# A change to a kernel

A Trainium2 kernel in Tile for eight cores. Each change is traced through the code before it is run; then its result is given, and at the end why.

## The inputs

From the reference program:

~~~python
D_MODEL = 1024
BATCH = 1
SEQ = 1024
DEPTH = 1
CHUNK = 64
SGU_BLOCK = 128
SGU_WIDTH = D_MODEL
SGU_GROUPS = 8
SGU_GROUP_DIM = SGU_WIDTH // SGU_GROUPS
RWKV_HEAD = 64
RWKV_WIDTH = D_MODEL
RWKV_HEADS = RWKV_WIDTH // RWKV_HEAD
DECAY_LORA = max(32, int(round(1.8 * D_MODEL ** 0.5 / 32)) * 32)
ICLR_LORA = max(32, int(round(1.8 * D_MODEL ** 0.5 / 32)) * 32)
GATE_LORA = max(32, int(round(0.6 * D_MODEL ** 0.8 / 32)) * 32)
D_FF = int(round(8 * D_MODEL / 3 / 128)) * 128
CONV_WIDTH = 3
LN_EPS = 1e-5
GN_EPS = 64e-5
ALPHA = (2.0 * DEPTH) ** 0.25
BETA = (8.0 * DEPTH) ** -0.25
SHIFT_W = 3 * RWKV_WIDTH + DECAY_LORA + ICLR_LORA + GATE_LORA
IN_COLS = 2 * SGU_WIDTH + SHIFT_W + 2 * D_MODEL
IN_SPLITS = [SGU_WIDTH, 2 * SGU_WIDTH, 2 * SGU_WIDTH + SHIFT_W]
RWKV_SPLITS = [RWKV_WIDTH, 2 * RWKV_WIDTH, 3 * RWKV_WIDTH, 3 * RWKV_WIDTH + DECAY_LORA,
               3 * RWKV_WIDTH + DECAY_LORA + ICLR_LORA]
_first_inputs = setup_float32
~~~

The reference program's inputs, by name, type and shape, before any split over the cores:

~~~text
x: bfloat16 [1, 1024, 1024]
ln_in_g: bfloat16 [1024]
ln_in_b: bfloat16 [1024]
w_in: bfloat16 [1, 1024, 7456]
b_gate: bfloat16 [1, 2048]
mu_shift: bfloat16 [1, 3360]
sgu_ln_g: bfloat16 [1, 1024]
sgu_ln_b: bfloat16 [1, 1024]
w_s: bfloat16 [1, 8, 128, 128]
b_s: bfloat16 [1, 8, 128]
w0: bfloat16 [1, 1024]
w2: bfloat16 [1, 64, 1024]
a0: bfloat16 [1, 1024]
a2: bfloat16 [1, 64, 1024]
g2: bfloat16 [1, 160, 1024]
k_k: bfloat16 [1, 1024]
k_a: bfloat16 [1, 1024]
r_k: bfloat16 [1, 16, 64]
lnx_g: bfloat16 [1, 1024]
lnx_b: bfloat16 [1, 1024]
w_o: bfloat16 [1, 1024, 1024]
ln1_g: bfloat16 [1, 1024]
ln1_b: bfloat16 [1, 1024]
w_up: bfloat16 [1, 1024, 5376]
conv_w: bfloat16 [1, 3, 2688]
conv_b: bfloat16 [1, 2688]
w_down: bfloat16 [1, 2688, 1024]
ln2_g: bfloat16 [1, 1024]
ln2_b: bfloat16 [1, 1024]
~~~

## The kernel

This version passes the check below. Parts that the changes do not touch are left out, as marked.

~~~python
import numpy as np
import ml_dtypes
from concourse import mybir
import concourse.bass as bass
F32 = mybir.dt.float32
BF = mybir.dt.bfloat16
AF = mybir.ActivationFunctionType
ALU = mybir.AluOpType
ALPHA = 2.0 ** 0.25
LN_EPS = 1e-5
GN_EPS = 64e-5
CDEC = 0.6065306597126334
ALL8 = ("core_a", "core_b", "hbm")
NF = 21
DFF = 2688
def input_shard_spec():
    s = {k: (None, ALL8) for k in ("sgu_ln_g", "sgu_ln_b", "w0", "a0", "k_k", "k_a", "lnx_g", "lnx_b")}
    s.update({k: (None, None, ALL8) for k in ("w2", "a2", "g2")})
    s["w_s"] = (None, ALL8, None, None)
    s["b_s"] = (None, ALL8, None)
    s["r_k"] = (None, ALL8, None)
    return s
# ... lines 23 to 38 left out
def kernel(tc, ins, outs):
    nc = tc.nc
    out = outs[0]
    V, A, G, P, S = nc.vector, nc.scalar, nc.gpsimd, nc.tensor, nc.sync
    groups = [list(range(8))]
    pid_s = S.partition_id()
    def load(o, i):
        return S.dma_start(out=o, in_=i if isinstance(i, bass.AP) else i[tuple(slice(None) for _ in i.shape)])
    import contextlib
    es = contextlib.ExitStack()
    with es:
        cst = es.enter_context(tc.sbuf_pool(name="cst", bufs=1))
        pj = es.enter_context(tc.psum_pool(name="pj", bufs=3))
        pr = es.enter_context(tc.psum_pool(name="pr", bufs=3))
        pz = es.enter_context(tc.psum_pool(name="pz", bufs=2))
        late = es.enter_context(tc.sbuf_pool(name="late", bufs=1))
        ph1 = contextlib.ExitStack()
        wts = ph1.enter_context(tc.sbuf_pool(name="wts", bufs=1))
        per = ph1.enter_context(tc.sbuf_pool(name="per", bufs=1))
        tmp = ph1.enter_context(tc.sbuf_pool(name="tmp", bufs=2))
        def PJ(dt=F32, shape=(128, 512)):
            return pj.tile(list(shape), dt, name="pjt", tag="pj")
        def PR(dt=F32, shape=(128, 512)):
            return pr.tile(list(shape), dt, name="prt", tag="pr")
        def PZ(shape=(128, 64)):
            return pz.tile(list(shape), F32, name="pzt", tag="pz")
        x2 = ins["x"][0]
        xall = [tmp.tile([128, 1024], BF, name="xb", tag="big", bufs=12) for _ in range(8)]
        pA = cst.tile([128, 128], BF, name="pA")
        pB = cst.tile([128, 128], BF, name="pB")
        pC = cst.tile([128, 128], BF, name="pC")
        pD = cst.tile([128, 128], BF, name="pD")
        for t in (pA, pD, pC, pB):
            V.memset(t[:], 0.0)
        ident = cst.tile([128, 128], BF, name="ident")
        G.memset(ident[:], 0.0)
        G.affine_select(out=ident[:], in_=ident[:], pattern=[[1, 128]], compare_op=ALU.not_equal, fill=1.0, base=0, channel_multiplier=-1)
        nhalf = cst.tile([128, 16], F32, name="nhalf")
        G.memset(nhalf[:], -0.5)
        ones1 = cst.tile([128, 128], BF, name="ones1")
        G.memset(ones1[:], 1.0)
        wi = ins["w_in"][0].rearrange("(k p) c -> p k c", p=128)
        wp = {}
        def load_w(nm, base):
            t = wts.tile([128, 8, 128], BF, name="w_" + nm)
            load(t[:], wi[:, :, bass.ds(pid_s * 128 + base, 128)])
            wp[nm] = t
        def xload(b):
            load(xall[b][:], x2[b * 128:(b + 1) * 128, :])
# ... lines 88 to 101 left out
        wlora = wts.tile([128, 8, 288], BF, name="wlora")
        LOFF = 2048 + 3072
# ... lines 104 to 106 left out
        tab = cst.tile([128, 1024], BF, name="tab")
        load(tab[:], nc.inline_tensor(_tables(), name="tabs"))
        w2p = cst.tile([128, 128], BF, name="w2p")
        a2p = cst.tile([128, 128], BF, name="a2p")
        w0r = cst.tile([1, 128], BF, name="w0r")
# ... lines 112 to 120 left out
        g2a = cst.tile([128, 128], BF, name="g2a")
        g2b = cst.tile([32, 128], BF, name="g2b")
# ... lines 123 to 131 left out
        wsr = cst.tile([128, 128], BF, name="wsr")
        load(wsr[:], ins["w_s"][0, 0])
        sgb = cst.tile([128, 128], BF, name="sgb")
        load(sgb[:], ins["sgu_ln_b"][:, :].broadcast_to([128, 128]))
        bsr = cst.tile([1, 128], BF, name="bsr")
# ... lines 137 to 139 left out
        xo = per.tile([128, 1024], BF, name="xo")
        load(xo[:], x2[bass.ds(pid_s * 128, 128), :])
        lnb0 = per.tile([128, 2, 1024], BF, name="lnb0")
        def load_bc(dst, nm):
            src = ins[nm].rearrange("(o c) -> o c", o=1) if len(ins[nm].shape) == 1 else ins[nm][:, :]
            load(dst, src.broadcast_to([128, 1024]))
        load_bc(lnb0[:, 0, :], "ln_in_g")
        load_bc(lnb0[:, 1, :], "ln_in_b")
        wo = late.tile([128, 8, 1024], BF, name="wo")
# ... lines 149 to 152 left out
        FCH = 3
        def load_up(pool, c, hv):
            t = pool.tile([128, 8, FCH * 128], BF, name="wup%d_%d" % (c, hv))
            o = hv * DFF + c * FCH * 128
            for q in range(2):
                load(t[:, q * 4:(q + 1) * 4, :], wur[:, q * 4:(q + 1) * 4, o:o + FCH * 128])
            for j in range(FCH):
                wupt[(hv, c * FCH + j)] = (t, j)
# ... lines 161 to 168 left out
        bone = tab[:, 448:576]
        cmat = tab[:, 576:640]
        moff = tab[:, 640:1024].rearrange("p (l t) -> p l t", l=6)
        pcol = cst.tile([128, 64], F32, name="pcol")
        pcd = cst.tile([128, 16], F32, name="pcd")
        pcb = cst.tile([128, 84], F32, name="pcb")
        dv = cst.tile([128, 16], F32, name="dv")
        C = lambda i: pcol[:, i:i + 1]
        D = lambda i: dv[:, i:i + 1]
        def cols(dst, src, lo, hi):
            ps = PR(BF, (128, 128))
            P.transpose(ps[:], src[:], ident[:])
            V.tensor_copy(dst[:, lo:hi], ps[:, lo:hi])
        def cols_A():
            cols(pcol, pA, 0, 9)
            V.tensor_scalar(dv[:, 0:6], pcol[:, 0:6], -1.0, 1.0, op0=ALU.mult, op1=ALU.add)
            V.tensor_scalar(dv[:, 6:7], C(6), 0.5, None, op0=ALU.mult)
            V.tensor_scalar(dv[:, 7:8], C(8), 0.5, None, op0=ALU.mult)
            V.tensor_scalar(dv[:, 8:9], C(8), -0.5, 1.0, op0=ALU.mult, op1=ALU.add)
        def cols_C():
            cols(pcol, pC, 9, 49)
            V.tensor_scalar(dv[:, 9:11], pcol[:, 12:14], 0.5, None, op0=ALU.mult)
            V.tensor_scalar(dv[:, 11:12], C(14), 0.5, None, op0=ALU.mult)
            cols(pcb, pB, 0, 84)
        xTp = per.tile([128, 8, 1032], BF, name="xTp")
        xT = xTp[:, :, 8:1032]
        V.memset(xTp[:, :, 7:8], 0.0)
        def ln_stats(src, pool, pfx):
            st = pool.tile([128, 2, 6], F32, name=pfx + "st")
            for q in range(2):
                V.bn_stats(st[:, q, :], src[:, q * 512:(q + 1) * 512])
            mv_ = pool.tile([128, 2], F32, name=pfx + "mv")
            V.bn_aggr(mv_[:], st[:].rearrange("p a b -> p (a b)"))
            rs = pool.tile([128, 1], F32, name=pfx + "rs")
            V.tensor_scalar(rs[:], mv_[:, 1:2], LN_EPS, None, op0=ALU.add)
            G.tensor_tensor(rs[:], rs[:], nhalf[:, 0:1], op=ALU.pow)
            return mv_, rs
        def ln_stats_act(src, pool, pfx):
            jk = tmp.tile([128, 1024], BF, name="jk", tag="big", bufs=12)
            mv_ = pool.tile([128, 2], F32, name=pfx + "mv")
            A.activation(jk[:], src, AF.Identity, scale=1.0 / 1024, accum_out=mv_[:, 0:1])
            ng = pool.tile([128, 1], F32, name=pfx + "ng")
            A.activation(ng[:], mv_[:, 0:1], AF.Copy, scale=-1.0)
            A.activation(jk[:], src, AF.Square, bias=ng[:], accum_out=mv_[:, 1:2])
            rs = pool.tile([128, 1], F32, name=pfx + "rs")
            V.tensor_scalar(rs[:], mv_[:, 1:2], 1.0 / 1024, LN_EPS, op0=ALU.mult, op1=ALU.add)
            G.tensor_tensor(rs[:], rs[:], nhalf[:, 0:1], op=ALU.pow)
            return mv_, rs
        ON_ACT = (1, 3, 5)
# ... lines 218 to 233 left out
        T5 = 512
        def proj(w, hf, m=128):
            ps = PJ()
            for k in range(8):
                P.matmul(ps[0:m, :], lhsT=w(k), rhs=xT[:, k, hf * T5:(hf + 1) * T5], start=k == 0, stop=k == 7)
            return ps
        last = {}
        def shift_mix(nm, w, i, hf, m=128):
            ps = proj(w, hf, m)
            o = tmp.tile([128, T5], BF, name="mx_" + nm)
            A.activation(o[0:m, :], ps[0:m, :], AF.Identity, scale=dv[0:m, i:i + 1])
            V.scalar_tensor_tensor(o[0:m, 1:T5], ps[0:m, 0:T5 - 1], pcol[0:m, i:i + 1], o[0:m, 1:T5], op0=ALU.mult, op1=ALU.add)
            if hf == 0:
                lt = per.tile([128, 1], F32, name="lt_" + nm)
                V.tensor_scalar(lt[0:m, :], ps[0:m, T5 - 1:T5], pcol[0:m, i:i + 1], None, op0=ALU.mult)
                last[nm] = lt
            else:
                V.tensor_tensor(o[0:m, 0:1], o[0:m, 0:1], last[nm][0:m, :], op=ALU.add)
            return o
        def c3(t):
            return t.rearrange("p (n t) -> p n t", t=64)
        def blk2(ps, n, lhs, rhs, start=True, stop=True):
            for h in range(2):
                sl = slice(64 * h, 64 * h + 64)
                P.matmul(ps(sl), lhsT=lhs(sl), rhs=rhs(sl), start=start, stop=stop, tile_position=(64 * h, 64 * h))
        Zt = per.tile([128, 17, 64], BF, name="Zt")
        V.memset(Zt[:, 0, :], 0.0)
        sgv = per.tile([128, 8, 128], BF, name="sgv")
        stv = per.tile([128, 8, 6], F32, name="stv")
        mixT = per.tile([128, 1024], BF, name="mixT")
        lo = per.tile([128, 3, 128], BF, name="lo")
        V.memset(lo[:, 2, :], 0.0)
        lg = per.tile([128, 8, 384], BF, name="lg")
        pid_p = P.partition_id()
        def lora_own():
            for j, (c0, m) in enumerate(((0, 128), (128, 128), (256, 32))):
                ps = PJ()
                for k in range(8):
                    P.matmul(ps[0:m, 0:129], lhsT=wlora[:, k, c0:c0 + m], rhs=xTp[:, k, bass.ds(pid_p * 128 + 7, 129)], start=k == 0, stop=k == 7)
                t = tmp.tile([128, 128], BF, name="lt")
                A.activation(t[0:m, :], ps[0:m, 1:129], AF.Identity, scale=dv[0:m, 3 + j:4 + j])
                V.scalar_tensor_tensor(t[0:m, :], ps[0:m, 0:128], pcol[0:m, 3 + j:4 + j], t[0:m, :], op0=ALU.mult, op1=ALU.add)
                if j == 0:
                    A.activation(lo[0:64, 0, :], t[0:64, :], AF.Tanh)
                    V.tensor_copy(lo[64:128, 0, :], t[64:128, :])
                else:
                    A.activation(t[0:m, :], t[0:m, :], AF.Tanh, scale=0.5)
                    V.tensor_scalar(lo[0:m, j, :], t[0:m, :], 0.25, 0.25, op0=ALU.mult, op1=ALU.add)
            with tc.collective(replica_groups=groups, shared_outs=[lg[:]], sems=1) as cc:
                (recv,) = cc.sems
                inc = cc.remote_dma_broadcast_einops(lg[:], lo[:].rearrange("p a b -> p (a b)"), remote_sem=recv, repeat="R p f -> S p R f")
                cc.wait_inc(recv, inc, acquire=[lg[:]])
        def bc_t(ap, n=8, w=64):
            return ap.unsqueeze(1).broadcast_to([128, n, w])
        def bc_n(ap, n=8, w=64):
            return ap.unsqueeze(2).broadcast_to([128, n, w])
        mixed = {}
        def rkv_proj(hf):
            for nm, i in (("k", 1), ("r", 0), ("v", 2)):
                mixed[nm, hf] = shift_mix(nm, lambda k: wp[nm][:, k, :], i, hf)
        def lgs(hf, j, m=128):
            return lg[0:m, hf * 4:(hf + 1) * 4, j * 128:(j + 1) * 128]
        def rwkv_half(hf):
            t0 = hf * T5
            kx, rx, vx = mixed["k", hf], mixed["r", hf], mixed["v", hf]
            psz = PR()
# ... lines 300 to 303 left out
            th = tmp.tile([128, T5], F32, name="th")
            A.activation(th[:], psz[:], AF.Tanh, scale=0.5)
            lw = tmp.tile([128, T5], BF, name="lw", tag="s", bufs=14)
            V.tensor_scalar(lw[:], th[:], 1.0, -0.5 * CDEC, op0=ALU.add, op1=ALU.mult)
            E1 = tmp.tile([128, T5], BF, name="E1")
            E0 = tmp.tile([128, T5], BF, name="E0", tag="s", bufs=14)
            E2 = tmp.tile([128, T5], BF, name="E2")
            PC = tmp.tile([128, 8], F32, name="PC")
# ... lines 312 to 323 left out
            psa = PR()
            P.matmul(psa[:], lhsT=a2p[:], rhs=lgs(hf, 0), start=True, stop=True)
            tha = tmp.tile([128, T5], BF, name="tha", tag="s", bufs=14)
            A.activation(tha[:], psa[:], AF.Tanh, scale=0.5, bias=D(6))
            kr = tmp.tile([128, T5], BF, name="kr", tag="s", bufs=14)
            V.tensor_scalar(kr[:], kx[:], C(7), None, op0=ALU.mult)
            sq = tmp.tile([128, T5], BF, name="sq", tag="s", bufs=14)
            A.activation(sq[:], kr[:], AF.Square)
            pss = PZ()
            for n in range(8):
                blk2(lambda s: pss[s, n:n + 1], n, lambda s: sq[s, n * 64:(n + 1) * 64], lambda s: ones1[s, 0:1])
            gam = tmp.tile([128, 8], F32, name="gam")
            V.tensor_scalar(gam[:], pss[:, 0:8], 1e-24, None, op0=ALU.max)
            V.reciprocal(gam[:], gam[:])
            gn = tmp.tile([128, 8], BF, name="gn")
            V.tensor_scalar(gn[:], gam[:], -1.0, None, op0=ALU.mult)
            mg = tmp.tile([128, 8, 2, 64], BF, name="mg", tag="big", bufs=12)
            for e in range(2):
                G.tensor_tensor(mg[:, :, e, :], bc_t(msk[:, e, :]), bc_n(gn[:]), op=ALU.mult)
            AR = tmp.tile([128, 8, 2, 64], BF, name="AR", tag="big", bufs=12)
            V.tensor_tensor(AR[:, :, 0, :], c3(kr[:]), c3(E0[:]), op=ALU.mult)
            ic = tmp.tile([128, T5], BF, name="ic", tag="s", bufs=14)
            V.tensor_scalar(ic[:], tha[:], 0.5, 0.5, op0=ALU.mult, op1=ALU.add)
            be = tmp.tile([128, T5], BF, name="be")
            V.tensor_tensor(be[:], kr[:], ic[:], op=ALU.mult)
            V.tensor_tensor(be[:], be[:], E2[:], op=ALU.mult)
            kf = tmp.tile([128, T5], BF, name="kf", tag="s", bufs=14)
            V.tensor_scalar(kf[:], tha[:], D(7), D(8), op0=ALU.mult, op1=ALU.add)
            kh = tmp.tile([128, T5], BF, name="kh")
            V.tensor_tensor(kh[:], kx[:], kf[:], op=ALU.mult)
            kt = tmp.tile([128, T5], BF, name="kt")
            V.tensor_tensor(kt[:], kh[:], E2[:], op=ALU.mult)
            V.tensor_tensor(AR[:, :, 1, :], c3(rx[:]), c3(E1[:]), op=ALU.mult)
            QA = tmp.tile([128, 8, 2, 64], BF, name="QA", tag="big", bufs=12)
            NA = tmp.tile([128, 8, 2, 64], BF, name="NA", tag="big", bufs=12)
# ... lines 359 to 369 left out
            def tok(src, rhs, nm):
                ps = PR()
                for n in range(8):
                    blk2(lambda s: ps[s, n * 64:(n + 1) * 64], n, lambda s: src(s, n), lambda s: rhs[s, :])
                return ps
            Rr = tmp.tile([128, 8, 128], BF, name="Rr", tag="big", bufs=12)
            ps = tok(lambda s, n: AR[s, n, 0, :], id64, "a")
            A.activation(Rr[:, :, 0:64], c3(ps[:]), AF.Copy)
            Bt = tmp.tile([128, 8, 64], BF, name="Bt")
            ps = tok(lambda s, n: be[s, n * 64:(n + 1) * 64], id64, "b")
            V.tensor_tensor(Bt[:], c3(ps[:]), bc_n(gn[:]), op=ALU.mult)
            Kt = tmp.tile([128, 8, 64], BF, name="Kt")
            ps = tok(lambda s, n: kt[s, n * 64:(n + 1) * 64], id64, "k")
            A.activation(Kt[:], c3(ps[:]), AF.Copy)
            Vt = tmp.tile([128, 8, 64], BF, name="Vt")
            ps = tok(lambda s, n: vx[s, n * 64:(n + 1) * 64], cmat, "v")
            A.activation(Vt[:], c3(ps[:]), AF.Copy)
            L = tmp.tile([128, 8, 64], BF, name="L")
            ps = tok(lambda s, n: QA[s, n, 0, :], id64, "l")
            A.activation(L[:], c3(ps[:]), AF.Copy)
            ps = PR()
# ... lines 391 to 393 left out
            Tt = tmp.tile([128, 8, 64], BF, name="Tt0", tag="s", bufs=14)
            V.tensor_tensor(Tt[:], QA[:, :, 0, :], bc_t(moff[:, 0, :]), op=ALU.mult)
            V.tensor_tensor(Tt[:], Tt[:], bc_t(id64), op=ALU.add)
            Tm = tmp.tile([128, 8, 64], BF, name="Tm0", tag="s", bufs=14)
            ps = tok(lambda s, n: Tt[s, n, :], id64, "t")
            A.activation(Tm[:], c3(ps[:]), AF.Copy)
            for l in range(1, 6):
                W = tmp.tile([128, 8, 64], BF, name="W%d" % (l % 2), tag="s", bufs=14)
                ps = PR()
                for n in range(8):
                    blk2(lambda s: ps[s, n * 64:(n + 1) * 64], n, lambda s: L[s, n, :], lambda s: Tt[s, n, :])
                V.tensor_tensor(W[:], c3(ps[:]), bc_t(moff[:, l, :]), op=ALU.mult)
                Tt2 = tmp.tile([128, 8, 64], BF, name="Tt%d" % (l % 2), tag="s", bufs=14)
                ps = PR()
                for n in range(8):
                    o_ = lambda s: ps[s, n * 64:(n + 1) * 64]
# ... lines 410 to 412 left out
                if l < 5:
                    Tm2 = tmp.tile([128, 8, 64], BF, name="Tm%d" % (l % 2), tag="s", bufs=14)
                    ps = PR()
                    for n in range(8):
                        o_ = lambda s: ps[s, n * 64:(n + 1) * 64]
# ... lines 418 to 420 left out
                    Tm = Tm2
                Tt = Tt2
            X = tmp.tile([128, 8, 128], BF, name="X", tag="big", bufs=12)
            for q in range(2):
# ... lines 425 to 429 left out
            MT = tmp.tile([128, 8, 64], BF, name="MT")
            ps = PR()
            for n in range(8):
                o_ = lambda s: ps[s, n * 64:(n + 1) * 64]
# ... lines 434 to 436 left out
            RA = tmp.tile([128, 8, 64], BF, name="RA")
            ps = PR()
            for n in range(8):
                blk2(lambda s: ps[s, n * 64:(n + 1) * 64], n, lambda s: X[s, n, 0:64], lambda s: QA[s, n, 1, :])
            V.tensor_tensor(RA[:], c3(ps[:]), AR[:, :, 1, :], op=ALU.add)
            for n in range(8):
                g = hf * 8 + n
                if g == 15:
                    break
                ps = PZ()
# ... lines 447 to 449 left out
                blk2(o_, n, lambda s: MT[s, n, :], lambda s: Zt[s, g, :], False, True)
                V.tensor_scalar(Zt[:, g + 1, :], ps[:, 0:64], PC[:, n:n + 1], None, op0=ALU.mult)
            psy = PR()
            for n in range(8):
                o_ = lambda s: psy[s, n * 64:(n + 1) * 64]
                blk2(o_, n, lambda s: X[s, n, 64:128], lambda s: QA[s, n, 1, :], True, False)
                blk2(o_, n, lambda s: Vt[s, n, :], lambda s: NA[s, n, 1, :], False, False)
                blk2(o_, n, lambda s: Zt[s, hf * 8 + n, :], lambda s: RA[s, n, :], False, True)
            y = tmp.tile([128, T5], BF, name="y", tag="s", bufs=14)
            A.activation(y[:], psy[:], AF.Copy)
            ysq = tmp.tile([128, T5], BF, name="ysq", tag="s", bufs=14)
            V.tensor_tensor(ysq[:], y[:], y[:], op=ALU.mult)
            psv = PZ()
            for n in range(8):
                blk2(lambda s: psv[s, n:n + 1], n, lambda s: ysq[s, n * 64:(n + 1) * 64], lambda s: ones1[s, 0:1])
            rsd = tmp.tile([128, 8], F32, name="rsd")
            V.tensor_scalar(rsd[:], psv[:, 0:8], 1.0 / 64, GN_EPS, op0=ALU.mult, op1=ALU.add)
            G.tensor_tensor(rsd[:], rsd[:], nhalf[:, 0:8], op=ALU.pow)
            Dg = tmp.tile([128, 8, 64], BF, name="Dg", tag="s", bufs=14)
# ... lines 469 to 472 left out
            V.tensor_scalar(y[:], y[:], C(10), C(11), op0=ALU.mult, op1=ALU.add)
            rkr = tmp.tile([128, T5], BF, name="rkr", tag="s", bufs=14)
            V.scalar_tensor_tensor(rkr[:], rx[:], C(9), kh[:], op0=ALU.mult, op1=ALU.mult)
            psb = PR()
            P.matmul(psb[:], lhsT=bone, rhs=rkr[:], start=True, stop=True)
            bn = tmp.tile([128, T5], BF, name="bn", tag="s", bufs=14)
            V.tensor_tensor(bn[:], vx[:], psb[:], op=ALU.mult)
            V.tensor_tensor(y[:], y[:], bn[:], op=ALU.add)
            psg = PR()
            P.matmul(psg[:], lhsT=g2a[:], rhs=lgs(hf, 1), start=True, stop=False)
            P.matmul(psg[:], lhsT=g2b[:], rhs=lgs(hf, 2, 32), start=False, stop=True)
            pgb = proj(lambda k: wp["gb"][:, k, :], hf)
            tgb = tmp.tile([128, T5], BF, name="tgb", tag="s", bufs=14)
            A.activation(tgb[:], pgb[:], AF.Tanh, scale=0.5, bias=D(10))
            gg = tmp.tile([128, T5], BF, name="gg", tag="s", bufs=14)
            V.scalar_tensor_tensor(gg[:], tgb[:], 1.0, psg[:], op0=ALU.add, op1=ALU.mult)
            V.tensor_tensor(mixT[:, t0:t0 + T5], y[:], gg[:], op=ALU.mult)
        def sgu_v(hf):
            for q in range(1):
                ps = PJ()
                for b in range(4):
                    blk = hf * 4 + b
                    for k in range(8):
                        P.matmul(ps[:, b * 128:(b + 1) * 128], lhsT=xT[:, k, blk * 128:(blk + 1) * 128], rhs=wp["sv"][:, k, :], start=k == 0, stop=k == 7)
                A.activation(sgv[:, hf * 4:(hf + 1) * 4, :].rearrange("p a b -> p (a b)"), ps[:], AF.Gelu)
                for b in range(4):
                    V.bn_stats(stv[:, hf * 4 + b, :], sgv[:, hf * 4 + b, :])
        def sgu_half(hf, rsv, mvv):
            t0 = hf * T5
            pu = proj(lambda k: wp["u"][:, k, :], hf)
            ug = tmp.tile([128, T5], BF, name="ug", tag="s", bufs=14)
            A.activation(ug[:], pu[:], AF.Gelu)
            pga = proj(lambda k: wp["ga"][:, k, :], hf)
            tga = tmp.tile([128, T5], BF, name="tga", tag="s", bufs=14)
            A.activation(tga[:], pga[:], AF.Tanh, scale=0.5, bias=D(9))
            psz = PJ()
            for b in range(4):
                blk = hf * 4 + b
                V.tensor_scalar(sgv[:, blk, :], sgv[:, blk, :], mvv[:, blk, 0:1], rsv[:, blk:blk + 1], op0=ALU.subtract, op1=ALU.mult)
                P.matmul(psz[:, b * 128:(b + 1) * 128], lhsT=sgv[:, blk, :], rhs=wsT[:], start=True, stop=True)
            zz = tmp.tile([128, T5], BF, name="zz")
            V.scalar_tensor_tensor(zz[:].rearrange("p (b t) -> p b t", b=4), psz[:].rearrange("p (b t) -> p b t", b=4), D(11),
                                   Cz[:].unsqueeze(1).broadcast_to([128, 4, 128]), op0=ALU.mult, op1=ALU.add)
            V.tensor_tensor(zz[:], zz[:], ug[:], op=ALU.mult)
            V.scalar_tensor_tensor(zz[:], tga[:], 1.0, zz[:], op0=ALU.add, op1=ALU.mult)
            return zz
        wsT = per.tile([128, 128], BF, name="wsT")
        Cz = per.tile([128, 128], F32, name="Cz")
        def sgu_consts():
            ps = PR(BF, (128, 128))
            P.transpose(ps[:], wsr[:], ident[:])
            V.tensor_copy(wsT[:], ps[:])
            V.memset(wsT[64:128, 0:64], 0.0)
            ps = PR(F32, (128, 128))
            P.matmul(ps[:], lhsT=sgb[:], rhs=wsT[:], start=True, stop=False)
            P.matmul(ps[:], lhsT=ones1[0:1, :], rhs=bsr[:], start=False, stop=True)
            V.tensor_scalar(Cz[:], ps[:], 0.5, None, op0=ALU.mult)
# ... lines 530 to 536 left out
        rwkv_half(0)
        sgu_v(0)
        sgu_v(1)
        sgu_consts()
        rst = per.tile([128, 8, 48], F32, name="rst")
        with tc.collective(replica_groups=groups, shared_outs=[rst[:]], sems=1) as cc:
            (recv,) = cc.sems
            inc = cc.remote_dma_broadcast_einops(rst[:], stv[:].rearrange("p a b -> p (a b)"), remote_sem=recv, repeat="R p f -> S p R f")
            cc.wait_inc(recv, inc, acquire=[rst[:]])
        mvv = per.tile([128, 8, 2], F32, name="mvv")
        for b in range(8):
            V.bn_aggr(mvv[:, b, :], rst[:, :, b * 6:(b + 1) * 6])
        rsv = per.tile([128, 8], F32, name="rsv")
        V.tensor_scalar(rsv[:], mvv[:, :, 1], LN_EPS, None, op0=ALU.add)
        G.tensor_tensor(rsv[:], rsv[:], nhalf[:, 0:8], op=ALU.pow)
        zzs = [sgu_half(hf, rsv, mvv) for hf in range(2)]
        rwkv_half(1)
        for hf in range(2):
            V.tensor_tensor(mixT[:, hf * T5:(hf + 1) * T5], mixT[:, hf * T5:(hf + 1) * T5], zzs[hf][:], op=ALU.add)
        xa = cst.tile([128, 1024], F32, name="xa")
        mvo, rso = ln_stats(xo[:], per, "lo")
        V.tensor_scalar(xa[:], xo[:], mvo[:, 0:1], rso[:], op0=ALU.subtract, op1=ALU.mult)
        G.tensor_tensor(xa[:], xa[:], lnb0[:, 0, :], op=ALU.mult)
        G.tensor_tensor(xa[:], xa[:], lnb0[:, 1, :], op=ALU.add)
        mk = cst.tile([128, 8, 128], BF, name="mk")
# ... lines 562 to 565 left out
        ph1.close()
        per = es.enter_context(tc.sbuf_pool(name="per2", bufs=1, reuse_waits="tile"))
        for c in range(4, 7):
            load_up(per, c, 1)
            load_up(per, c, 0)
        wdn = per.tile([128, NF, 1024], BF, name="wdn")
# ... lines 572 to 574 left out
        lnbc = per.tile([128, 4, 1024], BF, name="lnbc")
        for i, nm in enumerate(("ln1_g", "ln1_b", "ln2_g", "ln2_b")):
            load_bc(lnbc[:, i, :], nm)
        tmp = es.enter_context(tc.sbuf_pool(name="tmp2", bufs=3))
        h1 = per.tile([128, 1024], F32, name="h1", tag="hh")
# ... lines 580 to 585 left out
        x1n = per.tile([128, 1024], BF, name="x1n")
        V.tensor_scalar(x1n[:], h1[:], mv1[:, 0:1], rs1[:], op0=ALU.subtract, op1=ALU.mult)
        x1T = per.tile([128, 8, 130], BF, name="x1T")
# ... lines 589 to 599 left out
        hs = per.tile([128, 16], BF, name="hs")
        V.tensor_copy(hs[:].rearrange("p (k t) -> p k t", k=8), x1T[:, :, 128:130])
        hr = per.tile([128, 9, 16], BF, name="hr")
# ... lines 603 to 609 left out
        x1r = per.tile([128, 1024], F32, name="x1r")
        G.tensor_tensor(x1r[:], x1n[:], lnbc[:, 0, :], op=ALU.mult)
        G.tensor_tensor(x1r[:], x1r[:], lnbc[:, 1, :], op=ALU.add)
        vT = per.tile([128, NF, 128], BF, name="vT")
        hT = per.tile([128, NF, 128], BF, name="hT")
        W_ = lambda i, f: pcb[:, i * NF + f:i * NF + f + 1]
        def wsl(hv, f, k):
            t, j = wupt[(hv, f)]
            return t[:, k, j * 128:(j + 1) * 128]
        def val(f):
            ps = PR(F32, (128, 128))
            for k in range(8):
                P.matmul(ps[:], lhsT=wsl(1, f, k), rhs=x1T[:, k, 2:130], start=k == 0, stop=k == 7)
            A.activation(vT[:, f, :], ps[:], AF.Copy)
        def gate(f):
            ps = PJ(F32, (128, 130))
            for k in range(8):
                P.matmul(ps[:], lhsT=wsl(0, f, k), rhs=x1T[:, k, :], start=k == 0, stop=k == 7)
            t = tmp.tile([128, 128], F32, name="cv")
            A.activation(t[:], ps[:, 2:130], AF.Identity, scale=W_(2, f), bias=W_(3, f))
            V.scalar_tensor_tensor(t[:], ps[:, 1:129], W_(1, f), t[:], op0=ALU.mult, op1=ALU.add)
            V.scalar_tensor_tensor(t[:], ps[:, 0:128], W_(0, f), t[:], op0=ALU.mult, op1=ALU.add)
            ge = tmp.tile([128, 128], BF, name="ge")
            A.activation(ge[:], t[:], AF.Gelu)
            V.tensor_tensor(hT[:, f, :], ge[:], vT[:, f, :], op=ALU.mult)
        LEAD = 6
# ... lines 636 to 641 left out
        h2 = per.tile([128, 1024], F32, name="h2", tag="hh")
# ... lines 643 to 648 left out
        yo = per.tile([128, 1024], BF, name="yo")
# ... lines 650 to 652 left out
        yall = per.tile([128, 8, 1024], BF, name="yall")
# ... lines 654 to 659 left out
~~~

## The check

Each version is built for the chip and then run in the instruction-level simulator with its race detector on. The run must end, and the outputs must be finite and agree with the reference within bounds. A version can fail by a data race, a semaphore race, a deadlock, NaN or inf, wrong values, a read of memory that it has not written, or a refusal by the build. The simulator fills memory that was never written with NaN and refuses most reads of bytes that still belong to an earlier tile. Tile gives a tile its slot at its first write; tiles of one tag take their slots in the order in which the code first writes them, while other ready work may be reordered; a deadlock over slots is found when the kernel is built. The race detector takes semaphore waits and drains, with what follows from them, as order. Queue order serves between TensorE's matmuls and transposes, except in the row-tile case below; on another engine it does not order a compute instruction's write after an earlier compute instruction's read, whatever the distance. It also counts as data races, when nothing orders them, two engines on one PSUM bank and 32-partition quadrant, reads included; two matmuls from different row tiles of one tiling mode into one bank and quadrant; and two Pool instructions in which different Q7 cores both read or both write the same 16 partitions, the cores being counted from each operand's start partition. A wait on an engine's compute instruction covers its earlier compute instructions. Most reads of SBUF or PSUM bytes last written under another tensor's name are refused, padding included.

## Change 1, to the kernel above

~~~diff
--- before.py
+++ after.py
@@ -48,8 +48,8 @@
     es = contextlib.ExitStack()
     with es:
         cst = es.enter_context(tc.sbuf_pool(name="cst", bufs=1))
-        pj = es.enter_context(tc.psum_pool(name="pj", bufs=3))
-        pr = es.enter_context(tc.psum_pool(name="pr", bufs=3))
+        pj = es.enter_context(tc.psum_pool(name="pj", bufs=2))
+        pr = es.enter_context(tc.psum_pool(name="pr", bufs=4))
         pz = es.enter_context(tc.psum_pool(name="pz", bufs=2))
         late = es.enter_context(tc.sbuf_pool(name="late", bufs=1))
         ph1 = contextlib.ExitStack()
@@ -139,12 +139,9 @@
         load(pB[63:84, :], ins["conv_b"].rearrange("o (a b) -> (o a) b", b=128))
         xo = per.tile([128, 1024], BF, name="xo")
         load(xo[:], x2[bass.ds(pid_s * 128, 128), :])
-        lnb0 = per.tile([128, 2, 1024], BF, name="lnb0")
         def load_bc(dst, nm):
             src = ins[nm].rearrange("(o c) -> o c", o=1) if len(ins[nm].shape) == 1 else ins[nm][:, :]
             load(dst, src.broadcast_to([128, 1024]))
-        load_bc(lnb0[:, 0, :], "ln_in_g")
-        load_bc(lnb0[:, 1, :], "ln_in_b")
         wo = late.tile([128, 8, 1024], BF, name="wo")
         wur = ins["w_up"][0].rearrange("(k p) c -> p k c", p=128)
         wdr = ins["w_down"][0].rearrange("(f p) c -> p f c", p=128)
@@ -232,6 +229,7 @@
                 else:
                     V.tensor_scalar(dst, ps[:], pcd[:, k:k + 1], pcd[:, 8 + k:9 + k], op0=ALU.mult, op1=ALU.add)
         T5 = 512
+        NS = 14
         def proj(w, hf, m=128):
             ps = PJ()
             for k in range(8):
@@ -293,6 +291,50 @@
                 mixed[nm, hf] = shift_mix(nm, lambda k: wp[nm][:, k, :], i, hf)
         def lgs(hf, j, m=128):
             return lg[0:m, hf * 4:(hf + 1) * 4, j * 128:(j + 1) * 128]
+        add_, mul_, khs = {}, {}, {}
+        def fill(hf):
+            pgb = proj(lambda k: wp["gb"][:, k, :], hf)
+            tgb = tmp.tile([128, T5], BF, name="tgb", tag="s", bufs=NS)
+            A.activation(tgb[:], pgb[:], AF.Tanh, scale=0.5, bias=D(10))
+            yield
+            psg = PR()
+            P.matmul(psg[:], lhsT=g2a[:], rhs=lgs(hf, 1), start=True, stop=False)
+            P.matmul(psg[:], lhsT=g2b[:], rhs=lgs(hf, 2, 32), start=False, stop=True)
+            gg = tmp.tile([128, T5], BF, name="gg", tag="s", bufs=NS)
+            V.scalar_tensor_tensor(gg[:], tgb[:], 1.0, psg[:], op0=ALU.add, op1=ALU.mult)
+            mul_[hf] = tmp.tile([128, T5], BF, name="mul")
+            V.tensor_scalar(mul_[hf][:], gg[:], C(10), None, op0=ALU.mult)
+            yield
+            rkr = tmp.tile([128, T5], BF, name="rkr", tag="s", bufs=NS)
+            V.scalar_tensor_tensor(rkr[:], mixed["r", hf][:], C(9), khs[hf][:], op0=ALU.mult, op1=ALU.mult)
+            yield
+            psb = PR()
+            P.matmul(psb[:], lhsT=bone, rhs=rkr[:], start=True, stop=True)
+            bn = tmp.tile([128, T5], BF, name="bn")
+            V.tensor_tensor(bn[:], mixed["v", hf][:], psb[:], op=ALU.mult)
+            V.scalar_tensor_tensor(bn[:], bn[:], C(11), gg[:], op0=ALU.add, op1=ALU.mult)
+            yield
+            pu = proj(lambda k: wp["u"][:, k, :], hf)
+            ug = tmp.tile([128, T5], BF, name="ug", tag="s", bufs=NS)
+            A.activation(ug[:], pu[:], AF.Gelu)
+            yield
+            pga = proj(lambda k: wp["ga"][:, k, :], hf)
+            tga = tmp.tile([128, T5], BF, name="tga", tag="s", bufs=NS)
+            A.activation(tga[:], pga[:], AF.Tanh, scale=0.5, bias=D(9))
+            yield
+            V.scalar_tensor_tensor(ug[:], tga[:], 1.0, ug[:], op0=ALU.add, op1=ALU.mult)
+            psz = PJ()
+            for b in range(4):
+                blk = hf * 4 + b
+                V.tensor_scalar(sgv[:, blk, :], sgv[:, blk, :], mvv[:, blk, 0:1], rsv[:, blk:blk + 1], op0=ALU.subtract, op1=ALU.mult)
+                P.matmul(psz[:, b * 128:(b + 1) * 128], lhsT=sgv[:, blk, :], rhs=wsT[:], start=True, stop=True)
+            zz = tmp.tile([128, T5], BF, name="zz")
+            V.scalar_tensor_tensor(zz[:].rearrange("p (b t) -> p b t", b=4), psz[:].rearrange("p (b t) -> p b t", b=4), D(11),
+                                   Cz[:].unsqueeze(1).broadcast_to([128, 4, 128]), op0=ALU.mult, op1=ALU.add)
+            yield
+            V.tensor_tensor(zz[:], zz[:], ug[:], op=ALU.mult)
+            V.tensor_tensor(zz[:], zz[:], bn[:], op=ALU.add)
+            add_[hf] = zz
         def rwkv_half(hf):
             t0 = hf * T5
             kx, rx, vx = mixed["k", hf], mixed["r", hf], mixed["v", hf]
@@ -303,10 +345,10 @@
                 P.matmul(o_, lhsT=ones1[0:1, :], rhs=w0r[:], start=False, stop=True)
             th = tmp.tile([128, T5], F32, name="th")
             A.activation(th[:], psz[:], AF.Tanh, scale=0.5)
-            lw = tmp.tile([128, T5], BF, name="lw", tag="s", bufs=14)
+            lw = tmp.tile([128, T5], BF, name="lw", tag="s", bufs=NS)
             V.tensor_scalar(lw[:], th[:], 1.0, -0.5 * CDEC, op0=ALU.add, op1=ALU.mult)
             E1 = tmp.tile([128, T5], BF, name="E1")
-            E0 = tmp.tile([128, T5], BF, name="E0", tag="s", bufs=14)
+            E0 = tmp.tile([128, T5], BF, name="E0", tag="s", bufs=NS)
             E2 = tmp.tile([128, T5], BF, name="E2")
             PC = tmp.tile([128, 8], F32, name="PC")
             for q in range(2):
@@ -321,13 +363,15 @@
                 A.activation(o3(E0), pv[:, :, 1, :], AF.Exp)
                 A.activation(o3(E1), pv[:, :, 0, :], AF.Exp)
                 A.activation(PC[:, q * 4:(q + 1) * 4].rearrange("p (b e) -> p b e", b=2), pv[:, :, 0, :].rearrange("p b (e t) -> p b e t", e=2)[:, :, :, 63], AF.Exp)
+            yield
             psa = PR()
             P.matmul(psa[:], lhsT=a2p[:], rhs=lgs(hf, 0), start=True, stop=True)
-            tha = tmp.tile([128, T5], BF, name="tha", tag="s", bufs=14)
+            tha = tmp.tile([128, T5], BF, name="tha", tag="s", bufs=NS)
             A.activation(tha[:], psa[:], AF.Tanh, scale=0.5, bias=D(6))
-            kr = tmp.tile([128, T5], BF, name="kr", tag="s", bufs=14)
+            kr = tmp.tile([128, T5], BF, name="kr", tag="s", bufs=NS)
             V.tensor_scalar(kr[:], kx[:], C(7), None, op0=ALU.mult)
-            sq = tmp.tile([128, T5], BF, name="sq", tag="s", bufs=14)
+            yield
+            sq = tmp.tile([128, T5], BF, name="sq", tag="s", bufs=NS)
             A.activation(sq[:], kr[:], AF.Square)
             pss = PZ()
             for n in range(8):
@@ -340,20 +384,24 @@
             mg = tmp.tile([128, 8, 2, 64], BF, name="mg", tag="big", bufs=12)
             for e in range(2):
                 G.tensor_tensor(mg[:, :, e, :], bc_t(msk[:, e, :]), bc_n(gn[:]), op=ALU.mult)
+            yield
             AR = tmp.tile([128, 8, 2, 64], BF, name="AR", tag="big", bufs=12)
             V.tensor_tensor(AR[:, :, 0, :], c3(kr[:]), c3(E0[:]), op=ALU.mult)
-            ic = tmp.tile([128, T5], BF, name="ic", tag="s", bufs=14)
+            ic = tmp.tile([128, T5], BF, name="ic", tag="s", bufs=NS)
             V.tensor_scalar(ic[:], tha[:], 0.5, 0.5, op0=ALU.mult, op1=ALU.add)
             be = tmp.tile([128, T5], BF, name="be")
             V.tensor_tensor(be[:], kr[:], ic[:], op=ALU.mult)
             V.tensor_tensor(be[:], be[:], E2[:], op=ALU.mult)
-            kf = tmp.tile([128, T5], BF, name="kf", tag="s", bufs=14)
+            yield
+            kf = tmp.tile([128, T5], BF, name="kf", tag="s", bufs=NS)
             V.tensor_scalar(kf[:], tha[:], D(7), D(8), op0=ALU.mult, op1=ALU.add)
             kh = tmp.tile([128, T5], BF, name="kh")
+            khs[hf] = kh
             V.tensor_tensor(kh[:], kx[:], kf[:], op=ALU.mult)
             kt = tmp.tile([128, T5], BF, name="kt")
             V.tensor_tensor(kt[:], kh[:], E2[:], op=ALU.mult)
             V.tensor_tensor(AR[:, :, 1, :], c3(rx[:]), c3(E1[:]), op=ALU.mult)
+            yield
             QA = tmp.tile([128, 8, 2, 64], BF, name="QA", tag="big", bufs=12)
             NA = tmp.tile([128, 8, 2, 64], BF, name="NA", tag="big", bufs=12)
             for (dst, st_, useg) in ((QA, be, True), (NA, kt, False)):
@@ -367,6 +415,7 @@
                     m_ = (mg[:, q * 4:(q + 1) * 4].rearrange("p n e t -> p n (e t)") if useg
                           else tab[:, 256:384].unsqueeze(1).broadcast_to([128, 4, 128]))
                     V.tensor_tensor(dv_, pv, m_, op=ALU.mult)
+            yield
             def tok(src, rhs, nm):
                 ps = PR()
                 for n in range(8):
@@ -375,35 +424,44 @@
             Rr = tmp.tile([128, 8, 128], BF, name="Rr", tag="big", bufs=12)
             ps = tok(lambda s, n: AR[s, n, 0, :], id64, "a")
             A.activation(Rr[:, :, 0:64], c3(ps[:]), AF.Copy)
+            yield
             Bt = tmp.tile([128, 8, 64], BF, name="Bt")
             ps = tok(lambda s, n: be[s, n * 64:(n + 1) * 64], id64, "b")
             V.tensor_tensor(Bt[:], c3(ps[:]), bc_n(gn[:]), op=ALU.mult)
+            yield
             Kt = tmp.tile([128, 8, 64], BF, name="Kt")
             ps = tok(lambda s, n: kt[s, n * 64:(n + 1) * 64], id64, "k")
             A.activation(Kt[:], c3(ps[:]), AF.Copy)
+            yield
             Vt = tmp.tile([128, 8, 64], BF, name="Vt")
             ps = tok(lambda s, n: vx[s, n * 64:(n + 1) * 64], cmat, "v")
             A.activation(Vt[:], c3(ps[:]), AF.Copy)
+            yield
             L = tmp.tile([128, 8, 64], BF, name="L")
             ps = tok(lambda s, n: QA[s, n, 0, :], id64, "l")
             A.activation(L[:], c3(ps[:]), AF.Copy)
+            yield
             ps = PR()
             for n in range(8):
                 blk2(lambda s: ps[s, n * 64:(n + 1) * 64], n, lambda s: NA[s, n, 0, :], lambda s: Vt[s, n, :])
             A.activation(Rr[:, :, 64:128], c3(ps[:]), AF.Copy)
-            Tt = tmp.tile([128, 8, 64], BF, name="Tt0", tag="s", bufs=14)
+            yield
+            Tt = tmp.tile([128, 8, 64], BF, name="Tt0", tag="s", bufs=NS)
             V.tensor_tensor(Tt[:], QA[:, :, 0, :], bc_t(moff[:, 0, :]), op=ALU.mult)
             V.tensor_tensor(Tt[:], Tt[:], bc_t(id64), op=ALU.add)
-            Tm = tmp.tile([128, 8, 64], BF, name="Tm0", tag="s", bufs=14)
+            yield
+            Tm = tmp.tile([128, 8, 64], BF, name="Tm0", tag="s", bufs=NS)
             ps = tok(lambda s, n: Tt[s, n, :], id64, "t")
             A.activation(Tm[:], c3(ps[:]), AF.Copy)
             for l in range(1, 6):
-                W = tmp.tile([128, 8, 64], BF, name="W%d" % (l % 2), tag="s", bufs=14)
+                yield
+                W = tmp.tile([128, 8, 64], BF, name="W%d" % (l % 2), tag="s", bufs=NS)
                 ps = PR()
                 for n in range(8):
                     blk2(lambda s: ps[s, n * 64:(n + 1) * 64], n, lambda s: L[s, n, :], lambda s: Tt[s, n, :])
                 V.tensor_tensor(W[:], c3(ps[:]), bc_t(moff[:, l, :]), op=ALU.mult)
-                Tt2 = tmp.tile([128, 8, 64], BF, name="Tt%d" % (l % 2), tag="s", bufs=14)
+                yield
+                Tt2 = tmp.tile([128, 8, 64], BF, name="Tt%d" % (l % 2), tag="s", bufs=NS)
                 ps = PR()
                 for n in range(8):
                     o_ = lambda s: ps[s, n * 64:(n + 1) * 64]
@@ -411,7 +469,7 @@
                     blk2(o_, n, lambda s: id64[s, :], lambda s: Tt[s, n, :], False, True)
                 A.activation(Tt2[:], c3(ps[:]), AF.Copy)
                 if l < 5:
-                    Tm2 = tmp.tile([128, 8, 64], BF, name="Tm%d" % (l % 2), tag="s", bufs=14)
+                    Tm2 = tmp.tile([128, 8, 64], BF, name="Tm%d" % (l % 2), tag="s", bufs=NS)
                     ps = PR()
                     for n in range(8):
                         o_ = lambda s: ps[s, n * 64:(n + 1) * 64]
@@ -420,6 +478,7 @@
                     A.activation(Tm2[:], c3(ps[:]), AF.Copy)
                     Tm = Tm2
                 Tt = Tt2
+            yield
             X = tmp.tile([128, 8, 128], BF, name="X", tag="big", bufs=12)
             for q in range(2):
                 ps = PR()
@@ -427,6 +486,7 @@
                     n = q * 4 + n4
                     blk2(lambda s: ps[s, n4 * 128:(n4 + 1) * 128], n, lambda s: Tt[s, n, :], lambda s: Rr[s, n, :])
                 A.activation(X[:, q * 4:(q + 1) * 4, :], ps[:].rearrange("p (n e) -> p n e", n=4), AF.Copy)
+            yield
             MT = tmp.tile([128, 8, 64], BF, name="MT")
             ps = PR()
             for n in range(8):
@@ -434,59 +494,51 @@
                 blk2(o_, n, lambda s: X[s, n, 0:64], lambda s: Bt[s, n, :], True, False)
                 blk2(o_, n, lambda s: id64[s, :], lambda s: id64[s, :], False, True)
             A.activation(MT[:], c3(ps[:]), AF.Copy)
+            yield
             RA = tmp.tile([128, 8, 64], BF, name="RA")
             ps = PR()
             for n in range(8):
                 blk2(lambda s: ps[s, n * 64:(n + 1) * 64], n, lambda s: X[s, n, 0:64], lambda s: QA[s, n, 1, :])
             V.tensor_tensor(RA[:], c3(ps[:]), AR[:, :, 1, :], op=ALU.add)
+            yield
             for n in range(8):
                 g = hf * 8 + n
                 if g == 15:
                     break
+                if n:
+                    yield
                 ps = PZ()
                 o_ = lambda s: ps[s, 0:64]
                 blk2(o_, n, lambda s: Bt[s, n, :], lambda s: X[s, n, 64:128], True, False)
                 blk2(o_, n, lambda s: Kt[s, n, :], lambda s: Vt[s, n, :], False, False)
                 blk2(o_, n, lambda s: MT[s, n, :], lambda s: Zt[s, g, :], False, True)
                 V.tensor_scalar(Zt[:, g + 1, :], ps[:, 0:64], PC[:, n:n + 1], None, op0=ALU.mult)
+            yield
             psy = PR()
             for n in range(8):
                 o_ = lambda s: psy[s, n * 64:(n + 1) * 64]
                 blk2(o_, n, lambda s: X[s, n, 64:128], lambda s: QA[s, n, 1, :], True, False)
                 blk2(o_, n, lambda s: Vt[s, n, :], lambda s: NA[s, n, 1, :], False, False)
                 blk2(o_, n, lambda s: Zt[s, hf * 8 + n, :], lambda s: RA[s, n, :], False, True)
-            y = tmp.tile([128, T5], BF, name="y", tag="s", bufs=14)
+            y = tmp.tile([128, T5], BF, name="y", tag="s", bufs=NS)
             A.activation(y[:], psy[:], AF.Copy)
-            ysq = tmp.tile([128, T5], BF, name="ysq", tag="s", bufs=14)
+            yield
+            ysq = tmp.tile([128, T5], BF, name="ysq", tag="s", bufs=NS)
             V.tensor_tensor(ysq[:], y[:], y[:], op=ALU.mult)
             psv = PZ()
             for n in range(8):
                 blk2(lambda s: psv[s, n:n + 1], n, lambda s: ysq[s, n * 64:(n + 1) * 64], lambda s: ones1[s, 0:1])
+            V.tensor_tensor(y[:], y[:], mul_[hf][:], op=ALU.mult)
             rsd = tmp.tile([128, 8], F32, name="rsd")
             V.tensor_scalar(rsd[:], psv[:, 0:8], 1.0 / 64, GN_EPS, op0=ALU.mult, op1=ALU.add)
             G.tensor_tensor(rsd[:], rsd[:], nhalf[:, 0:8], op=ALU.pow)
-            Dg = tmp.tile([128, 8, 64], BF, name="Dg", tag="s", bufs=14)
+            yield
+            Dg = tmp.tile([128, 8, 64], BF, name="Dg", tag="s", bufs=NS)
             V.tensor_tensor(Dg[:], bc_t(id64), bc_n(rsd[:]), op=ALU.mult)
             psr = PR()
             P.matmul(psr[:], lhsT=bone, rhs=Dg[:].rearrange("p a b -> p (a b)"), start=True, stop=True)
             V.tensor_tensor(y[:], y[:], psr[:], op=ALU.mult)
-            V.tensor_scalar(y[:], y[:], C(10), C(11), op0=ALU.mult, op1=ALU.add)
-            rkr = tmp.tile([128, T5], BF, name="rkr", tag="s", bufs=14)
-            V.scalar_tensor_tensor(rkr[:], rx[:], C(9), kh[:], op0=ALU.mult, op1=ALU.mult)
-            psb = PR()
-            P.matmul(psb[:], lhsT=bone, rhs=rkr[:], start=True, stop=True)
-            bn = tmp.tile([128, T5], BF, name="bn", tag="s", bufs=14)
-            V.tensor_tensor(bn[:], vx[:], psb[:], op=ALU.mult)
-            V.tensor_tensor(y[:], y[:], bn[:], op=ALU.add)
-            psg = PR()
-            P.matmul(psg[:], lhsT=g2a[:], rhs=lgs(hf, 1), start=True, stop=False)
-            P.matmul(psg[:], lhsT=g2b[:], rhs=lgs(hf, 2, 32), start=False, stop=True)
-            pgb = proj(lambda k: wp["gb"][:, k, :], hf)
-            tgb = tmp.tile([128, T5], BF, name="tgb", tag="s", bufs=14)
-            A.activation(tgb[:], pgb[:], AF.Tanh, scale=0.5, bias=D(10))
-            gg = tmp.tile([128, T5], BF, name="gg", tag="s", bufs=14)
-            V.scalar_tensor_tensor(gg[:], tgb[:], 1.0, psg[:], op0=ALU.add, op1=ALU.mult)
-            V.tensor_tensor(mixT[:, t0:t0 + T5], y[:], gg[:], op=ALU.mult)
+            V.tensor_tensor(mixT[:, t0:t0 + T5], y[:], add_[hf][:], op=ALU.add)
         def sgu_v(hf):
             for q in range(1):
                 ps = PJ()
@@ -497,25 +549,6 @@
                 A.activation(sgv[:, hf * 4:(hf + 1) * 4, :].rearrange("p a b -> p (a b)"), ps[:], AF.Gelu)
                 for b in range(4):
                     V.bn_stats(stv[:, hf * 4 + b, :], sgv[:, hf * 4 + b, :])
-        def sgu_half(hf, rsv, mvv):
-            t0 = hf * T5
-            pu = proj(lambda k: wp["u"][:, k, :], hf)
-            ug = tmp.tile([128, T5], BF, name="ug", tag="s", bufs=14)
-            A.activation(ug[:], pu[:], AF.Gelu)
-            pga = proj(lambda k: wp["ga"][:, k, :], hf)
-            tga = tmp.tile([128, T5], BF, name="tga", tag="s", bufs=14)
-            A.activation(tga[:], pga[:], AF.Tanh, scale=0.5, bias=D(9))
-            psz = PJ()
-            for b in range(4):
-                blk = hf * 4 + b
-                V.tensor_scalar(sgv[:, blk, :], sgv[:, blk, :], mvv[:, blk, 0:1], rsv[:, blk:blk + 1], op0=ALU.subtract, op1=ALU.mult)
-                P.matmul(psz[:, b * 128:(b + 1) * 128], lhsT=sgv[:, blk, :], rhs=wsT[:], start=True, stop=True)
-            zz = tmp.tile([128, T5], BF, name="zz")
-            V.scalar_tensor_tensor(zz[:].rearrange("p (b t) -> p b t", b=4), psz[:].rearrange("p (b t) -> p b t", b=4), D(11),
-                                   Cz[:].unsqueeze(1).broadcast_to([128, 4, 128]), op0=ALU.mult, op1=ALU.add)
-            V.tensor_tensor(zz[:], zz[:], ug[:], op=ALU.mult)
-            V.scalar_tensor_tensor(zz[:], tga[:], 1.0, zz[:], op0=ALU.add, op1=ALU.mult)
-            return zz
         wsT = per.tile([128, 128], BF, name="wsT")
         Cz = per.tile([128, 128], F32, name="Cz")
         def sgu_consts():
@@ -534,30 +567,48 @@
         lora_own()
         rkv_proj(1)
         cols_C()
-        rwkv_half(0)
         sgu_v(0)
         sgu_v(1)
-        sgu_consts()
         rst = per.tile([128, 8, 48], F32, name="rst")
         with tc.collective(replica_groups=groups, shared_outs=[rst[:]], sems=1) as cc:
             (recv,) = cc.sems
             inc = cc.remote_dma_broadcast_einops(rst[:], stv[:].rearrange("p a b -> p (a b)"), remote_sem=recv, repeat="R p f -> S p R f")
             cc.wait_inc(recv, inc, acquire=[rst[:]])
+        sgu_consts()
         mvv = per.tile([128, 8, 2], F32, name="mvv")
-        for b in range(8):
-            V.bn_aggr(mvv[:, b, :], rst[:, :, b * 6:(b + 1) * 6])
         rsv = per.tile([128, 8], F32, name="rsv")
-        V.tensor_scalar(rsv[:], mvv[:, :, 1], LN_EPS, None, op0=ALU.add)
-        G.tensor_tensor(rsv[:], rsv[:], nhalf[:, 0:8], op=ALU.pow)
-        zzs = [sgu_half(hf, rsv, mvv) for hf in range(2)]
-        rwkv_half(1)
-        for hf in range(2):
-            V.tensor_tensor(mixT[:, hf * T5:(hf + 1) * T5], mixT[:, hf * T5:(hf + 1) * T5], zzs[hf][:], op=ALU.add)
+        def sgu_stats():
+            for b in range(8):
+                V.bn_aggr(mvv[:, b, :], rst[:, :, b * 6:(b + 1) * 6])
+            V.tensor_scalar(rsv[:], mvv[:, :, 1], LN_EPS, None, op0=ALU.add)
+            G.tensor_tensor(rsv[:], rsv[:], nhalf[:, 0:8], op=ALU.pow)
+        def run(gens):
+            live = list(gens)
+            rnd = 0
+            while live:
+                for it in list(live):
+                    g_, st_, ev = it
+                    if rnd >= st_ and (rnd - st_) % ev == 0:
+                        try:
+                            next(g_)
+                        except StopIteration:
+                            live.remove(it)
+                rnd += 1
+        def fills():
+            sgu_stats()
+            yield
+            for hf in range(2):
+                yield from fill(hf)
+                yield
+        run([(rwkv_half(0), 0, 1), (rwkv_half(1), 1, 1), (fills(), 12, 1)])
+        lnb0 = [tmp.tile([128, 1024], BF, name="lnb0", tag="big", bufs=12) for _ in range(2)]
+        load_bc(lnb0[0][:], "ln_in_g")
+        load_bc(lnb0[1][:], "ln_in_b")
         xa = cst.tile([128, 1024], F32, name="xa")
         mvo, rso = ln_stats(xo[:], per, "lo")
         V.tensor_scalar(xa[:], xo[:], mvo[:, 0:1], rso[:], op0=ALU.subtract, op1=ALU.mult)
-        G.tensor_tensor(xa[:], xa[:], lnb0[:, 0, :], op=ALU.mult)
-        G.tensor_tensor(xa[:], xa[:], lnb0[:, 1, :], op=ALU.add)
+        G.tensor_tensor(xa[:], xa[:], lnb0[0][:], op=ALU.mult)
+        G.tensor_tensor(xa[:], xa[:], lnb0[1][:], op=ALU.add)
         mk = cst.tile([128, 8, 128], BF, name="mk")
         with tc.collective(replica_groups=groups, shared_outs=[mk[:]], sems=1) as cc:
             (recv,) = cc.sems
~~~

### Trace

1. Hunks in order.
 - Pools: `pj` 3 to 2 banks, `pr` 3 to 4, `pz` stays 2.
 - `lnb0` leaves `per`; it returns later as two `big` tiles.
 - `NS = 14` names the old `s` count.
 - New generator `fill(hf)`: takes the gate, bonus and SGU tail; tags `mul`, `bn`, `zz`, and `s`.
 - `rwkv_half` gains `yield`s; its tail uses `mul_[hf]` and `add_[hf]`; `khs[hf]` is stored.
 - `sgu_half` is removed.
 - Driver: `sgu_v` and the `rst` collective move ahead, then `sgu_stats`, `run`, `fills`, and the loads of `lnb0`.

2. PSUM. 2 + 4 + 2 = 8 banks of 2 KiB, which is all of them. Is any bank held across a `yield`? In `fill`, `pgb` is read by `A.activation(tgb...)` before its yield, `psg` and `psb` are each consumed in their own segment, and `psz` is read by the `zz` line before its yield. In `rwkv_half` the `ps` of each segment is evacuated in that segment. No PSUM tile crosses a yield, so two `pj` slots suffice in program order.

3. SBUF. `lnb0` gave back 2 × 1024 × 2 = 4096 bytes per partition. `mul` adds 2 × 1024 and `bn`, now its own tag, adds 2 × 1024. The net is 0. The new `lnb0` uses existing `big` slots of 2048 bytes.

4. Round numbering, from the yields. For half 0: round 0 `psz`, 1 `psa`, 2 `sq`, 3 `AR`, 4 `kf/kh`, 5 `QA/NA`, 6 `Rr`, 7 `Bt`, 8 `Kt`, 9 `Vt`, 10 `L`, 11 the NA·Vt product, 12 `Tt`, 13 `Tm`. Each l from 1 to 5 takes two rounds: l=1 is 14 and 15, l=5 is 22 and 23. Then 24 `X`, 25 `MT`, 26 `RA`, 27 state n=0, up to 34 for n=7, 35 `psy`, 36 `ysq`, 37 the tail. Half 1 runs the same body starting in round 1, so each number is one higher.

5. Do the dictionary entries exist when read? `fills` starts at round 12 with `sgu_stats`. `fill(0)` runs 13 to 20, so `mul_[0]` is made at 14 and `add_[0]` at 20; half 0 reads them at 36 and 37. `fill(1)` runs 21 to 28; half 1 reads at 37 and 38. `khs[0]` is set at 4 and read at 15; `khs[1]` is set at 5 and read at 23. All close. `mvv` and `rsv` are written at 12 and read at 19 and 27.

6. Tag `s`, 14 slots. Mid ladder, a half at its Tt2 segment holds old Tt, old Tm, W, Tt2 and Tm2, 5 at most; the other, stopped at a yield, holds at most Tt, Tm and W, 3. `fill` holds at most `tgb`, `gg` or `rkr` beside another, 3 as an upper count. That is 11, under 14. Tag `big`: mg, AR, QA, NA, Rr, X for two halves make 12 at most, the count of slots; the earlier `xb` and `jk` come before, and `ln_in_half` is not printed, so its releases are not judged here. `lnb0` takes two slots later, when mg and others have ended.

7. Algebra of the tail. `y*mul_` gives y·gg·C(10); times `psr` gives the normalised term; `bn` is (bn + C(11))·gg; `zz` adds the SGU part. The sum equals the old ((y·r)·C10 + C11 + bn)·gg + zz. `V.scalar_tensor_tensor(bn[:], bn[:], C(11), gg[:], ...)` has all SBUF operands at partition 0, and `psg` or `psb` is the only PSUM tensor in its instruction. Legal.

8. The state chain between halves. `V.memset(Zt[:, 0, :], 0.0)` is the only printed initial write. The loop reads `Zt[s, g, :]` and writes `Zt[:, g + 1, :]`, with `g = hf * 8 + n`. Before the change, `rwkv_half(0)` ran to its end before `rwkv_half(1)` began, so slice 8 was written by half 0 with n=7. Does the interleave keep that?
 - Round 27: half 0, n=0: reads slice 0, writes slice 1.
 - Round 28: half 0, n=1: reads 1, writes 2. Then half 1, n=0, g=8: reads slice 8, writes 9.
 - Round 34: half 0, n=7 writes slice 8. Half 1 is then at n=6, g=14, reading slice 14.
 The first write of slice 8 is traced six rounds after its read. `run` passes start 1 and period 1 for half 1, and `for n in range(8)` with `if n: yield` is the same for both, so nothing holds half 1 back.

9. Could Tile still order the write first? It records dependencies in the order in which instructions are traced. The matmul of round 28 is traced before the write of slice 8, so that pair becomes a write after a read: the write is made to wait for the stale read. The order is therefore fixed the wrong way, not raced. The lines left out around 447 belong to the `blk2` operands of the same loop and the diff shows them; they contain no write of slice 8.

10. What does the read find? `Zt` is a single `per` tile of 17 slices, and slice 8 has no writer at that time. `per` is a phase-one pool, opened before any other pool is closed, and `Zt` is the only tile of its name in it, so no earlier tile supplied values there. The moving operand of `blk2(o_, n, lambda s: MT[s, n, :], lambda s: Zt[s, g, :], False, True)` is therefore never-written memory, holding the NaN fill. If such a read were let through, the NaN would accumulate into `ps`, reach `Zt[:, 9, :]` and then `psy` of half 1.

11. Remaining places. The `rst` collective now precedes the halves, but `stv` is complete after both `sgu_v` calls, and `cc.wait_inc(recv, inc, acquire=[rst[:]])` still precedes `bn_aggr`. `sgu_consts` precedes `fill`'s use of `wsT` and `Cz`. `lnb0` loads precede both multiplies under their own names.

12. Weighing. The early read of `Zt[:, 8, :]` occurs on every schedule and every core, and no other fault was found. The forecast is a read of never-written memory at half 1's first state step; the alternative label is the NaN that it would carry onward.

Verdict before the run: it reads memory that it has not written, or goes out of bounds (chance of passing: 3 in 100).

### Result

The version read memory that it had not written, or went out of bounds.

~~~text
concourse.bass_interp.WorkerFailure: Worker process crashed during simulation: 1 (exit code 1), 2 (exit code 1), 3 (exit code 1), 4 (exit code 1), 5 (exit code 1), 6 (exit code 1), 7 (exit code 1), 8 (exit code 1)
Worker 1 raised RuntimeError: Attempt to read data for sbuf tensor Zt_243 (id: 53) accessed memory that's uninitialized
(The other workers' errors are in this exception's `raised`, and on stderr.)
~~~

## Trying a fix

Steps 8 to 10 found it: the message's `Zt_243` is tile `Zt`, whose slice 8 half 1 reads at round 28 and half 0 writes at 34. The repair must trace the write first; starting half 1 at round 8 puts its read at 35 and keeps the interleave.

~~~diff
--- before.py
+++ after.py
@@ -601,5 +601,5 @@
                 yield from fill(hf)
                 yield
-        run([(rwkv_half(0), 0, 1), (rwkv_half(1), 1, 1), (fills(), 12, 1)])
+        run([(rwkv_half(0), 0, 1), (rwkv_half(1), 8, 1), (fills(), 12, 1)])
         lnb0 = [tmp.tile([128, 1024], BF, name="lnb0", tag="big", bufs=12) for _ in range(2)]
         load_bc(lnb0[0][:], "ln_in_g")
~~~

Half 1's first state step falls in round 35, after slice 8's write in 34, so Tile records the read as dependent on it. `khs[1]` is set in round 12 and read in 23; `add_[1]` is made in 28 and read in 44. Tag `s` needs at most about 13 of 14 slots, and no PSUM tile crosses a yield. The remaining risk is a fault behind the first, such as in the earlier `rst` collective. Chance of passing: 88 in 100.

The patched version passed the check.

The run confirms that starting half 1 at round 8 is enough and that no second fault stood behind the first; the patched version was not run on a chip. The patch cures the fault. It gives up seven rounds of overlap, one more than needed: at start 7 both steps share round 34, and `run` advances half 0 first. Extra yields in half 1 just before its state loop would also do.

## Why change 1 failed

Tile keeps dependencies in traced order, so a read traced before any writer cannot wait for a later write. Half 1's first state step needs what half 0's last one makes. In the original, `rwkv_half(1)` followed `rwkv_half(0)` whole, which kept the write first.

A chip would be harmed too: half 1 would start from leftover SBUF bytes instead of half 0's final state (not run).

The trace in hindsight. The forecast was right. Step 8 decided it; its rounds recount. Step 4's numbers recount for half 0, and for half 1 up to its n=6, as do step 5's for the fills: `fill(0)` fills rounds 13 to 20, `fill(1)` 21 to 28, with `khs[1]` read at 23. Step 3's sum, 4096 bytes out and 4096 in, holds. Steps 4 and 5 are false about half 1's tail: at g = 15 its loop breaks before the `yield` of n=7, so from `psy` on it runs in the same rounds as half 0, and it reads `mul_[1]` and `add_[1]` in rounds 36 and 37, not 37 and 38. Both entries exist by then, so the verdict does not change. Step 6 rested partly on the unprinted `ln_in_half` and counted tag `s` only in the ladder. Step 10's NaN was conditional; the simulator refused the read instead. No second fault was named, and the patched version, using the same pools and tags, passed the check, which closes the doubts over build space and slots there.

To carry over. When two bodies that carry state through one tile are interleaved as generators, count the yields up to each read that crosses from one body to the other and up to the write that supplies it, and check that the write comes earlier in traced order: in an earlier round, or in the same round with the producer advanced first.
